# A change to a kernel

A Trainium2 kernel in Tile for eight cores. Each change is traced through the code before it is run; then its result is given, and at the end why.

## The inputs

From the reference program:

~~~python
D_MODEL = 1024
BATCH = 1
SEQ = 256
DEPTH = 2
GRID_W = 64
CTX_LEN = 256
Q_BLOCK = 128
EPS = 1e-6
ROPE_BASE = 10000.0
N_MOD = 6
SC_WIDTH = D_MODEL // 2
SC_IN = 3 * SC_WIDTH
SC_KERNEL = 3
MLA_V = 128
MLA_NOPE = 128
MLA_ROPE = 64
MLA_HEADS = (D_MODEL - SC_WIDTH) // MLA_V
MLA_Q_RANK = 3 * D_MODEL // 8
MLA_KV_RANK = D_MODEL // 4
EVEN_IN = SC_IN + MLA_Q_RANK + MLA_KV_RANK + MLA_ROPE
MLA_SCALE = (MLA_NOPE + MLA_ROPE) ** -0.5
DIFF_WIDTH = 3 * D_MODEL // 4
DIFF_HEAD = 64
DIFF_HEADS = DIFF_WIDTH // (2 * DIFF_HEAD)
DIFF_SCALE = DIFF_HEAD ** -0.5
FNET_WIDTH = D_MODEL - DIFF_WIDTH
FNET_GROUPS = 4
FNET_GROUP_DIM = FNET_WIDTH // FNET_GROUPS
ODD_IN = 3 * DIFF_WIDTH + FNET_WIDTH
D_FF = ((8 * D_MODEL // 3 + 127) // 128) * 128
N_EXPERTS = 8
TOP_K = 2
kernel_name = 'hybrid_diffusion_conv_mla_diffattn_fnet_moe'
_drawn_inputs = setup_float32
def setup_float32(seed: int = 0) -> dict:
    key = jax.random.key(0)
    ks = iter(list(jax.random.split(key, 32)))
    ne, no = (DEPTH + 1) // 2, DEPTH // 2
    D, F, E = D_MODEL, D_FF, N_EXPERTS
    def nrm(shape, std):
        return std * jax.random.normal(next(ks), shape, jnp.float32)
    def gain(shape):
        return 1.0 + nrm(shape, 0.02)
    return {
        'x': nrm((BATCH, SEQ, D), 1.0),
        'c': nrm((BATCH, D), 1.0),
        'ctx': nrm((BATCH, CTX_LEN, D), 1.0),
        'c_ctx': nrm((D,), 1.0),
        'ev_mod_w': nrm((ne, D, N_MOD * D), 0.5 * D ** -0.5),
        'ev_mod_b': nrm((ne, N_MOD * D), 0.02),
        'ev_norm_g': gain((ne, 4, D)),
        'ev_w_in': nrm((ne, D, EVEN_IN), D ** -0.5),
        'ev_conv_w': nrm((ne, SC_KERNEL, SC_WIDTH), SC_KERNEL ** -0.5),
        'ev_q_norm_g': gain((ne, MLA_Q_RANK)),
        'ev_w_uq': nrm((ne, MLA_Q_RANK, MLA_HEADS * (MLA_NOPE + MLA_ROPE)), MLA_Q_RANK ** -0.5),
        'ev_kv_norm_g': gain((ne, MLA_KV_RANK)),
        'ev_w_ukv': nrm((ne, MLA_KV_RANK, MLA_HEADS * (MLA_NOPE + MLA_V)), MLA_KV_RANK ** -0.5),
        'ev_w_out': nrm((ne, D, D), D ** -0.5),
        'ev_ffn_gate': nrm((ne, D, F), D ** -0.5),
        'ev_ffn_up': nrm((ne, D, F), D ** -0.5),
        'ev_ffn_down': nrm((ne, F, D), F ** -0.5),
        'od_mod_w': nrm((no, D, N_MOD * D), 0.5 * D ** -0.5),
        'od_mod_b': nrm((no, N_MOD * D), 0.02),
        'od_norm_g': gain((no, 4, D)),
        'od_w_in': nrm((no, D, ODD_IN), D ** -0.5),
        'od_lambda': nrm((no, 4, DIFF_HEAD), 0.1),
        'od_subln_g': gain((no, 2 * DIFF_HEAD)),
        'od_w_out': nrm((no, D, D), D ** -0.5),
        'od_router': nrm((no, D, E), D ** -0.5),
        'od_exp_gate': nrm((no, E, D, F), D ** -0.5),
        'od_exp_up': nrm((no, E, D, F), D ** -0.5),
        'od_exp_down': nrm((no, E, F, D), F ** -0.5),
    }
def setup_float32(seed=0):
    import zlib
    import numpy as np
    out = dict(_drawn_inputs(seed))
    spreads = {}
    factors = {'ev_q_norm_g': 4.879, 'ev_kv_norm_g': 7.227, 'od_subln_g': 4.159}
    for name, (base, spread) in spreads.items():
        noise = np.random.default_rng([zlib.crc32(name.encode()), seed]).standard_normal(out[name].shape)
        drawn = base * np.exp(spread * noise) if base else spread * noise
        out[name] = __import__('jax').numpy.asarray(drawn.astype(out[name].dtype))
    for name, factor in factors.items():
        out[name] = (out[name] * factor).astype(out[name].dtype)
    return out
def setup_inputs():
    return {k: jnp.asarray(v).astype(jnp.bfloat16) for k, v in setup_float32(0).items()}
~~~

## The kernel

This version passes the check below. Parts that the changes do not touch are left out, as marked.

~~~python
import math
from contextlib import ExitStack
import numpy as np
import ml_dtypes
import concourse.bass as bass
from concourse import mybir
ACT = mybir.ActivationFunctionType
ALU = mybir.AluOpType
AX = mybir.AxisListType
BF = mybir.dt.bfloat16
F32 = mybir.dt.float32
FH = mybir.dt.float16
# ... lines 13 to 17 left out
ds = bass.ds
# ... lines 19 to 30 left out
def _tables():
    t = {}
    p = np.arange(128)
    eye = np.eye(128)
    pair = (p[:, None] % 64 == p[None, :] % 64).astype(float)
    quad = (p[:, None] % 32 == p[None, :] % 32).astype(float)
    onesbd = np.ones((128, 128))
    ltri = (p[:, None] < p[None, :]).astype(float)
    swap = np.zeros((128, 128))
    for i in range(128):
        swap[(i // 64) * 64 + (i + 32) % 64, i] = 1.0
    iota = np.broadcast_to(np.arange(256.0), (128, 256))
    k = np.arange(64)
    ang = 2 * np.pi * np.outer(k, k) / 64
    c64, s64 = np.cos(ang) / 8, np.sin(ang) / 8
    bd = np.zeros((128, 256))
    for g in range(2):
        bd[g * 64:g * 64 + 64, g * 64:g * 64 + 64] = c64
        bd[g * 64:g * 64 + 64, 128 + g * 64:128 + g * 64 + 64] = s64
    sel16 = np.zeros((128, 8, 64))
# ... lines 51 to 59 stand in the diff
    cos, sin = np.cos(a), np.sin(a)
    kp = np.zeros((8, 64, 128))
    for r in range(8):
        kp[r, :32, 0:32] = cos[r * 32:r * 32 + 32]
        kp[r, :32, 32:64] = cos[r * 32:r * 32 + 32]
        kp[r, :32, 64:96] = -sin[r * 32:r * 32 + 32]
        kp[r, :32, 96:128] = sin[r * 32:r * 32 + 32]
        kp[r, 32:, 0:64] = 1.0
    t["kp"] = kp.astype(np.float32)
    cT = np.concatenate([cos.T, cos.T], 0)
    sT = np.concatenate([-sin.T, sin.T], 0)
    qp = np.zeros((2, 64, 2, 128))
# ... lines 72 to 74 left out
    t["qp"] = qp.astype(np.float32)
    t["rd"] = np.concatenate([np.concatenate([cT, cT], 0), np.concatenate([sT, sT], 0)], 1).astype(np.float32)
    kk = np.arange(256)
    ang = 2 * np.pi * np.outer(kk, kk) / 256
    cc, ss = np.cos(ang) / 16, -np.sin(ang) / 16
    dft = np.zeros((8, 128, 2, 2, 32))
    for r in range(8):
        for i in range(2):
            dft[r, :, i, 0] = cc[i * 128:i * 128 + 128, r * 32:r * 32 + 32]
            dft[r, :, i, 1] = ss[i * 128:i * 128 + 128, r * 32:r * 32 + 32]
    t["dft"] = dft.astype(ml_dtypes.bfloat16)
    return t
def kernel(tc, ins, outs):
    nc = tc.nc
    V, S, G, PE, SP = nc.vector, nc.scalar, nc.gpsimd, nc.tensor, nc.sync
    pid = nc.partition_id()
    half = pid % 2
    hd = pid // 2
    own_half = pid // 4
    tb = {k: nc.inline_tensor(v, name="tb_" + k) for k, v in _tables().items()}
    def after(dma, anchor):
        tc.add_manual_dep(dma.ins, anchor.ins.name, mybir.DependencyInfo(mybir.DependencyClass.Sync, mybir.DependencyReason.DATA), reason="pace")
        return dma
    with ExitStack() as es:
        big = es.enter_context(tc.sbuf_pool(name="big", bufs=1))
        sm = es.enter_context(tc.sbuf_pool(name="sm", bufs=1))
# ... lines 101 to 103 left out
        def ps(shape, dt=F32):
            n = 512 if dt == F32 else 1024
            return pp.tile([128, n], dt, name="bank", tag="bank")
        OV1, AW, OV2, CM, LR, LRN = 0, 49152, 94208, 139264, 161280, 27904
        def bt(shape, name, off, dt=BF):
# ... lines 109 to 112 left out
            def tile(self, shape, dt, name):
                n = 4 if dt == F32 else 2
                for d in shape[1:]:
                    n *= d
                n = (n + 31) // 32 * 32
                o = self.o
                self.o += n
                assert self.o <= self.end, (name, self.o - self.end)
                return big.tile(shape, dt, name=name, offset=o)
        la, lc = Arena(AW, 45056), Arena(OV2 + 35840, 9216)
        LH = 14400
        lbe, lbl, lb = Arena(LR, LH), Arena(LR, LH), Arena(LR + LH, LRN - LH)
        m1w = bt([128, 8, 256], "m1w", OV1)
        xin = bt([128, 4, 1024], "xin", OV1 + 4096)
        xn = bt([128, 4, 1024], "xn", OV1 + 12288, FH)
        hT = bt([128, 8, 512], "hT", OV1 + 20480, FH)
        wlow = bt([128, 8, 704], "wlow", OV1 + 28672)
        evr = bt([128, 8, 512], "evr", OV1 + 39936)
        odm = bt([128, 8, 768], "odm", OV2)
        wcv = bt([128, 8, 384], "wcv", OV2 + 12288)
        fg = bt([128, 8, 352], "fg", OV2 + 18432)
        fu = bt([128, 8, 352], "fu", OV2 + 24064)
        fd = bt([128, 3, 1024], "fd", OV2 + 29696)
        com = bt([128, 6144], "com", CM, FH)
        zall = com[:, :].rearrange("p (R f) -> p R f", R=8)
        frv = com[:, 0:4096].rearrange("p (R f) -> p R f", R=8)
        atr = bt([128, 8, 64], "atr", CM + 12288, FH)
# ... lines 140 to 153 stand in the diff
        S.dma_start(out=c2[:, 0, :], in_=ins["c"][0].rearrange("(p k) -> p k", p=128))
        S.dma_start(out=c2[:, 1, :], in_=ins["c_ctx"].rearrange("(p k) -> p k", p=128))
        S.dma_start(out=cf[:], in_=tb["cf"][:, :])
        SP.dma_start(out=m1w[:], in_=ins["ev_mod_w"][0].rearrange("(p k) f -> p k f", p=128)[:, :, ds(pid * 256, 256)])
        xo64 = lbe.tile([64, 1024], BF, name="xo64")
        SP.dma_start(out=xo64[0:32, :], in_=ins["x"][0, ds(pid * 32, 32), :])
        SP.dma_start(out=xo64[32:64, :], in_=ins["ctx"][0, ds(pid * 32, 32), :])
        br = lb.tile([1, 768], BF, name="br")
# ... lines 162 to 168 stand in the diff
        wukv = la.tile([128, 2, 256], BF, name="wukv")
# ... lines 170 to 181 stand in the diff
            after(SP.dma_start(out=wuq[:, :, 0:192], in_=uqr[:, :, ds(hd * 192, 192)]), anchor)
            after(SP.dma_start(out=wuq[:, :, 192:224], in_=uqr[:, :, ds(hd * 192 + 160, 32)]), anchor)
# ... lines 184 to 202 stand in the diff
                for v, t in enumerate((ins["x"], ins["ctx"])):
                    p0 = h * 64 + v * 32
                    after(SP.dma_start(out=xo[p0:p0 + 32, :], in_=t[0, ds(pid * 32, 32), h * 512:h * 512 + 512]), anchor)
        def load_odm(anchor):
            omr = ins["od_mod_w"][0].rearrange("(p k) f -> p k f", p=128)
            for i in range(4):
                after(SP.dma_start(out=odm[:, 2 * i:2 * i + 2], in_=omr[:, 2 * i:2 * i + 2]), anchor)
            after(SP.dma_start(out=brod[:], in_=ins["od_mod_b"][0:1, :]), anchor)
        def load_og(anchor):
            after(SP.dma_start(out=fd[:, 0:2, :], in_=ins["ev_ffn_down"][0, 0:256].rearrange("(k p) f -> p k f", p=128)), anchor)
            after(SP.dma_start(out=fd[0:96, 2, :], in_=ins["ev_ffn_down"][0, 256:352]), anchor)
            for nm, i in (("og1", 1), ("og2", 2), ("og3", 3)):
                t = (lbl if nm != "og3" else sm).tile([128, 256], BF, name=nm)
                for q in range(4):
                    after(SP.dma_start(out=t[q * 32:q * 32 + 32, :], in_=ins["od_norm_g"][0, i:i + 1, q * 256:q * 256 + 256].broadcast_to([32, 256])), anchor)
                ngs[nm] = t
            after(SP.dma_start(out=rob[:], in_=ins["od_router"][0].rearrange("(k p) e -> p k e", p=128)), anchor)
        def load_ffn(anchor):
            after(SP.dma_start(out=fg[:], in_=ins["ev_ffn_gate"][0].rearrange("(k p) f -> p k f", p=128)), anchor)
            after(SP.dma_start(out=fu[:], in_=ins["ev_ffn_up"][0].rearrange("(k p) f -> p k f", p=128)), anchor)
        wgt = [bt([128, 8, 256], f"wg{i}", OV1 + i * 4096) for i in range(11)]
        gr = ins["od_exp_gate"][0, 0].rearrange("(k p) f -> p k f", p=128)
        ur = ins["od_exp_up"][0, 0].rearrange("(k p) f -> p k f", p=128)
        dr = ins["od_exp_down"][0, 0].rearrange("(k p) f -> p k f", p=128)
        def load_wg(i, anchor):
            after(SP.dma_start(out=wgt[i][:], in_=gr[:, :, i * 256:i * 256 + 256]), anchor)
        idh = sm.tile([128, 128], FH, name="idh")
        V.tensor_copy(idh[:], ident)
        ones = sm.tile([1, 32], BF, name="ones")
        V.memset(ones[:], 0.0)
        zer = sm.tile([128, 128], BF, name="zer")
# ... lines 234 to 237 left out
        def rstd(ssum, inv, name, p=128, n=1, lo=0, dep=None):
            ms = wk.tile([128, 4], F32, name="ms")
            m_ = V.tensor_scalar(ms[lo:lo + p, :n], ssum, inv, EPS, ALU.mult, ALU.add)
            if dep is not None:
                after(m_, dep)
            rs = wk.tile([128, 4], F32, name="rs")
            G.tensor_tensor(out=rs[lo:lo + p, :n], in0=ms[lo:lo + p, :n], in1=mhalf[lo:lo + p, :n], op=ALU.pow)
            return rs
        cc_cm = tc.collective(replica_groups=GROUPS, shared_outs=[t[:] for t in (mA, evall, odall, com, atr, cvr, h2a)], sems=8)
        cc = cc_cm.__enter__()
        semi = [0]
        def xchg(cc, out, in_, **pat):
            s = cc.sems[semi[0]]
            semi[0] += 1
            inc = cc.remote_dma_broadcast_einops(out, in_, remote_sem=s, **pat)
            cc.wait_inc(s, inc, acquire=[out])
        AG = dict(repeat="R p f -> S p R f")
        A2A = dict(rearrange="R p S f -> S p R f")
        th = sm.tile([128, 2, 8], F32, name="th")
        anc_th = S.activation(th[:], c2[:], ACT.Tanh, scale=0.5)
        after(S.dma_start(out=rows[0:8, :], in_=ins["ev_norm_g"][0, 0].rearrange("(k p) -> k p", p=128)), anc_th)
        after(S.dma_start(out=rows[11:17:2, :], in_=ins["ev_q_norm_g"][0].rearrange("(k p) -> k p", p=128)), anc_th)
        after(S.dma_start(out=rows[12:16:2, :], in_=ins["ev_kv_norm_g"][0].rearrange("(k p) -> k p", p=128)), anc_th)
        after(S.dma_start(out=rows[8:11, :], in_=ins["ev_conv_w"][0][:, ds(hd * 128, 128)]), anc_th)
        after(S.dma_start(out=rows[17:18, :], in_=ins["od_subln_g"][0:1, :]), anc_th)
        sc_ = sm.tile([128, 2, 8], F32, name="sc_")
        V.scalar_tensor_tensor(sc_[:], th[:], 1.0, c2[:], ALU.add, ALU.mult)
        sl = sm.tile([128, 4, 8], BF, name="sl")
        V.tensor_scalar(sl[:, 0:2], sc_[:], 0.5, None, ALU.mult)
        V.scalar_tensor_tensor(sl[:, 2:4], sc_[:], 0.5, sl[:, 0:2], ALU.mult, ALU.subtract)
        pm = ps([128, 2, 4])
        pmv = pm[:, 0:8].rearrange("p (j v) -> p j v", v=4)
        for j in range(2):
            for k in range(8):
                PE.matmul(pmv[:, j, :], lhsT=m1w[:, k, j * 128:j * 128 + 128], rhs=sl[:, :, k], start=k == 0, stop=False)
            PE.matmul(pmv[:, j, :], lhsT=br[:, j * 128:j * 128 + 128], rhs=ones[:, 0:4], start=False, stop=True)
# ... lines 274 to 280 stand in the diff
        rowT = sm.tile([128, 32], F32, name="rowT")
        V.tensor_copy(rowT[:], prow[:, 0:32])
# ... lines 283 to 289 stand in the diff
        S.activation(jz[0:64, :], xo64[:], ACT.Square, accum_out=so1[:])
        ro = rstd(so1[:], 1.0 / 1024, "own", p=64)
        xnf = lbe.tile([64, 1024], F32, name="xnf")
        V.tensor_scalar(xnf[:], xo64[:], ro[0:64, 0:1], None, ALU.mult)
        pxo = ps([128, 512])
        for k in range(8):
            PE.transpose(pxo[:, k * 64:k * 64 + 64], xnf[:, k * 128:k * 128 + 128], eyef[0:64, 0:64])
        hf = lbe.tile([128, 8, 2, 32], F32, name="hf")
        hhl = lbe.tile([128, 2, 8, 64], FH, name="hhl")
        V.tensor_tensor(hf[:], pxo[:].rearrange("p (k v t) -> p k v t", k=8, v=2), A1[:].unsqueeze(3).broadcast_to([128, 8, 2, 32]), ALU.mult)
        V.tensor_tensor(hf[:], hf[:], mAv[:, 0:8, :].unsqueeze(3).broadcast_to([128, 8, 2, 32]), ALU.add)
        hff = hf[:].rearrange("p k v t -> p k (v t)")
        V.tensor_copy(hhl[:, 0], hff)
        V.tensor_tensor(hhl[:, 1], hff, hhl[:, 0], ALU.subtract)
        pz = ps([128, 512])
        for n_ in range(16):
            k, a = n_ // 2, n_ % 2
            PE.matmul(pz[0:64, 0:384], lhsT=hhl[:, a, k, :], rhs=wlow[:, k, 0:384], start=n_ == 0, stop=n_ == 15)
            PE.matmul(pz[64:128, 0:320], lhsT=hhl[:, a, k, :], rhs=wlow[:, k, 384:704], start=n_ == 0, stop=n_ == 15)
        Z = lb.tile([128, 384], F32, name="Z")
        V.memset(Z[:], 0.0)
        sz = sm.tile([128, 1], F32, name="sz")
# ... lines 312 to 326 stand in the diff
        zf_ = lb.tile([128, 384], F32, name="zf_")
        zs = lb.tile([128, 2, 384], FH, name="zs")
        V.tensor_tensor(zf_[:].rearrange("p (a t) -> p a t", a=6), pzt[:, 0:384].rearrange("p (a t) -> p a t", a=6), rowT[:, 11:17].unsqueeze(2).broadcast_to([128, 6, 64]), ALU.mult)
        V.tensor_copy(zs[:, 0], zf_[:])
        anc_z = V.tensor_tensor(zs[:, 1], zf_[:], zs[:, 0], ALU.subtract)
        xchg(cc, zall, zs[:].rearrange("p a f -> p (a f)"), **AG)
        load_mid(anc_z)
        ss = sm.tile([128, 4], F32, name="ss4")
        for i in range(4):
            junk = junks[i % 2]
            if i % 2 == 0:
# ... lines 338 to 346 stand in the diff
            o = (k % 2) * 512
            for i in range(4):
                PE.transpose(pt[:, o + i * 128:o + i * 128 + 128], xn[:, i, k * 128:k * 128 + 128], idh[:])
            for v in range(2):
                src, dst = pt[:, o + v * 256:o + v * 256 + 256], hT[:, k, v * 256:v * 256 + 256]
                if (2 * k + v) % 5 < 3:
                    e = V.tensor_scalar(dst, src, A1[:, k, v:v + 1], mAv[:, k, v:v + 1], ALU.mult, ALU.add)
# ... lines 354 to 359 stand in the diff
        rof = sm.tile([128, 8, 8], F32, name="rof")
        for c in range(2):
            for v in range(2):
                anc_c0 = (S.copy if c else V.tensor_copy)(zc[:, c, v, :].rearrange("p (R t) -> p R t", R=8), zv[:, :, c, 1, v * 32:v * 32 + 32])
        load_odm(anc_c0)
        load_ffn(anc_c0)
        pq, ppe, pk, pv = ps([128, 256]), ps([64, 512]), ps([128, 512]), ps([128, 512])
        zw = com[:, :].rearrange("p (R a c u t) -> p R a c u t", R=8, a=2, c=3, u=2)
        for n_ in range(6):
            c, a = n_ // 2, n_ % 2
            f = dict(start=n_ == 0, stop=n_ == 5)
            PE.matmul(pq[:, 0:256], lhsT=wuq[:, c, 0:128], rhs=zw[:, ds(half * 4, 4), a, c, 0, :], **f)
        for n_ in range(6):
            c, a = n_ // 2, n_ % 2
            f = dict(start=n_ == 0, stop=n_ == 5)
            PE.matmul(ppe[0:64, 0:256], lhsT=wuq[:, c, 128:192], rhs=zw[:, ds(half * 4, 4), a, c, 0, :], **f)
        for n_ in range(6):
            c, a = n_ // 2, n_ % 2
            f = dict(start=n_ == 0, stop=n_ == 5)
            PE.matmul(ppe[0:64, 256:384], lhsT=wuq[:, c, 192:256], rhs=zw[:, ds(half * 4, 4), a, c, 0, 0:32], **f)
# ... lines 380 to 383 left out
        G.tensor_tensor(out=kpe[:], in0=zw[0:64, :, 0, 2, 1, :].rearrange("p R (v t) -> p v R t", v=2), in1=zw[0:64, :, 1, 2, 1, :].rearrange("p R (v t) -> p v R t", v=2), op=ALU.add)
        kpef = kpe[:].rearrange("p v R t -> p (v R t)")
# ... lines 386 to 390 left out
        V.tensor_copy(qT[:], pq[:, 0:256].rearrange("p (R v t) -> p v R t", R=4, v=2))
        kT = lc.tile([128, 2, 8, 32], F32, name="kT")
        S.copy(kT[:], pk[:].rearrange("p (R v t) -> p v R t", R=8, v=2))
# ... lines 394 to 404 left out
        kTf = kT[:].rearrange("p v R t -> p (v R t)")
        qTf = qT[:].rearrange("p v R t -> p v (R t)")
# ... lines 407 to 410 left out
        def softmax(psrc, n, scale, out):
            mx = wk.tile([128, 1], F32, name="mx")
            V.reduce_max(mx[:], psrc, axis=AX.X)
            V.tensor_scalar(mx[:], mx[:], -scale, None, ALU.mult)
            sm_ = wk.tile([128, 1], F32, name="smx")
            S.activation(out, psrc, ACT.Exp, bias=mx[:], scale=scale, accum_out=sm_[:])
# ... lines 417 to 419 left out
        P = lc.tile([128, 768], FH, name="P")
        for (o, n, src) in ((0, 512, sl_[:]), (512, 256, sc2_[:, 0:256])):
            rc = softmax(src, n, MLA_SCALE, P[:, o:o + n])
            V.tensor_scalar(P[:, o:o + n], P[:, o:o + n], rc[:], None, ALU.mult)
        ppt = ps([128, 768], FH)
        PT = lc.tile([128, 6, 128], FH, name="PT")
# ... lines 426 to 428 left out
        S.copy(PT[:, 4:6].rearrange("p a b -> p (a b)"), ppt[:, 512:768])
        po = ps([128, 256])
        for i in range(4):
            PE.matmul(po[:, 0:128], lhsT=Vt[:, i, :], rhs=PT[:, i, :], start=i == 0, stop=i == 3)
        for i in range(2):
            PE.matmul(po[:, 128:256], lhsT=Vt[:, 2 + i, :], rhs=PT[:, 4 + i, :], start=i == 0, stop=i == 1)
        ats = la.tile([128, 8, 2, 32], FH, name="ats")
        pov = po[:, 0:256].rearrange("p (v R t) -> p R v t", v=2, R=4)
# ... lines 437 to 506 stand in the diff
        py = ps([128, 512])
        for i in range(8):
            if i < 4:
                lh = cvr[:, 2 * i:2 * i + 2, :].rearrange("p a t -> p (a t)")
            else:
# ... lines 512 to 514 left out
        def sumsq_rstd(src, mat, n):
            jk = ps([128, 512])
            s1 = wk.tile([128, 1], F32, name="s1")
            a = S.activation(jk[:, 0:n], src, ACT.Square, accum_out=s1[:])
            pr = ps([128, 1])
            PE.matmul(pr[:, 0:1], lhsT=mat, rhs=s1[:], start=True, stop=True)
            return rstd(pr[:, 0:1], 1.0 / 1024, "n"), a
        def add_norm(py, xres, Gv, mat, n, xname, pool):
# ... lines 523 to 526 left out
            V.scalar_tensor_tensor(x1[:], t[:, 0:n], rs[:, 0:1], xres[:], ALU.mult, ALU.add)
            return x1, a
        def norm_mod(x1, SCv, SHv, mat, n, hdst):
# ... lines 530 to 532 left out
            V.scalar_tensor_tensor(hdst, t[:, 0:n], rs[:, 0:1], SHv[:], ALU.mult, ALU.add)
        def to_T2(h, name):
            pt = ps([128, 512], FH)
            for j in range(4):
                PE.transpose(pt[:, j * 128:j * 128 + 128], h[:, j * 128:j * 128 + 128], idh[:])
            hs = lbl.tile([128, 2, 4, 64], FH, name=name)
            ptv = pt[:, 0:512].rearrange("p (j h t) -> p h j t", j=4, h=2)
            V.tensor_copy(hs[:, 0], ptv[:, 0])
            S.copy(hs[:, 1], ptv[:, 1])
            return hs
        x1, anc_a = add_norm(py[:], xo, G1, pairm, 512, "x1", la)
        h2 = lbl.tile([128, 512], FH, name="h2")
# ... lines 545 to 552 stand in the diff
        for c in range(3):
            w = fw[c]
            pg, pu = ps([128, 512]), ps([128, 512])
            for k in range(8):
                anc_g = PE.matmul(pg[0:w, :], lhsT=fg[:, k, c * 128:c * 128 + w], rhs=h2v[:, :, k, :], start=k == 0, stop=k == 7)
                if c == 0 and k == 0:
                    for i in range(11):
                        load_wg(i, anc_g)
            for k in range(8):
                PE.matmul(pu[0:w, :], lhsT=fu[:, k, c * 128:c * 128 + w], rhs=h2v[:, :, k, :], start=k == 0, stop=k == 7)
            sg = wsg.tile([128, 512], FH, name="sg")
            anc_b = S.activation(sg[0:w, :], pg[0:w, :], ACT.Silu)
            V.tensor_tensor(hid[0:w, c, :], pu[0:w, :], sg[0:w, :], ALU.mult)
        fsd = bt([128, 8, 512], "fsd", OV2, FH)
        fsv = fsd[:].rearrange("p S (j h t) -> p S j h t", j=4, h=2)
        for k in range(8):
# ... lines 569 to 575 left out
            else:
                S.copy(fsv[:, :, k % 4, k // 4, :], pdv)
        xchg(cc, frv, fsd[:], **A2A)
        dm1 = sm.tile([1, 1], F32, name="dm1")
        S.activation(dm1[:], hid[0:1, 2, 511:512], ACT.Exp)
        SH1 = bc2(False, 0, lbl, "SH1")
        SC1 = bc2(False, 1, lbl, "SC1", ngs["og0"], True)
        cc_cm.__exit__(None, None, None)
        l1, l1b = Arena(LR + LH, LRN - LH), Arena(LR, LH)
        lamt = l1.tile([128, 256], BF, name="lamt")
        after(SP.dma_start(out=lamt[:], in_=ins["od_lambda"][0].rearrange("a d -> (a d)").unsqueeze(0).broadcast_to([128, 256])), anc_b)
        rdt = l1.tile([128, 512], F32, name="rdt")
        after(SP.dma_start(out=rdt[:], in_=tb["rd"][:, :]), anc_b)
        dft = l1.tile([128, 2, 2, 32], BF, name="dft")
        after(SP.dma_start(out=dft[:], in_=tb["dft"][ds(pid, 1)].rearrange("o p a b f -> (o p) a b f")), anc_b)
        h1a = bt([128, 8, 512], "h1a", CM + 13824, FH)
        dd_cm = tc.collective(replica_groups=GROUPS, shared_outs=[t[:] for t in (h1a,)], sems=1)
        cc = dd_cm.__enter__()
# ... lines 594 to 599 left out
        for j in range(4):
            for R in range(8):
                anc_f = PE.matmul(pf[:, j * 128:j * 128 + 128], lhsT=frr[:, R, j, :], rhs=ident, start=R == 0, stop=R == 7)
                if j == 0 and R == 0:
                    wqkv = bt([128, 8, 384], "wqkv", OV2 + 18432)
# ... lines 605 to 615 left out
        at1 = bt([128, 8, 32], "at1", CM, FH)
# ... lines 617 to 620 left out
        cc = ee_cm.__enter__()
        semi[0] = 0
        OG1 = bc4(2, "OG1", ngs["og1"])
        OSH2 = bc4(3, "OSH2")
        OSC2 = bc4(4, "OSC2", ngs["og2"], True)
        OG2 = bc4(5, "OG2", ngs["og3"])
        x2q = l1b.tile([128, 256], F32, name="x2q")
        for q in range(4):
            e = (V, G)[q % 2]
# ... lines 630 to 637 left out
        V.tensor_scalar(nlam[:], lw[:, 3:4], lw[:, 2:3], -LAM_INIT, ALU.subtract, ALU.add)
        gsub = sm.tile([128, 1], F32, name="gsub")
        V.tensor_scalar(gsub[:], rowT[:, 17:18], 1.0 - LAM_INIT, None, ALU.mult)
        V.tensor_copy(rof[:], rob[:])
        def warm(n, lh, rh):
            sb_ = ps([128, 512])
            for _ in range(n):
                PE.matmul(sb_[:], lhsT=lh, rhs=rh, start=True, stop=True)
        h1f = h1s[:].rearrange("p h j t -> p (h j t)")
        warm(8, h1f[:, 0:128], h1f)
# ... lines 648 to 657 stand in the diff
                for i in range(4):
# ... lines 659 to 677 stand in the diff
        V.tensor_tensor(qT1[:], ra[:, 0].rearrange("p R t -> p (R t)"), rb[:, 0].rearrange("p R t -> p (R t)"), ALU.add)
        V.tensor_tensor(kT1[:, :, 0, :], ra[:, 1], rb[:, 1], ALU.add)
        S.copy(kT1[:, :, 1, :], pk1v[:, :, 1, :])
        kT1f = kT1[:].rearrange("p R v t -> p (R v t)")
        for i in range(4):
            for k in range(8):
                for g in range(2):
                    PE.matmul(pv1[g * 64:g * 64 + 64, i * 128:i * 128 + 128], lhsT=h1v[:, 2 * i + g, k, :], rhs=wqkv[:, k, 256:384], start=k == 0, stop=k == 7)
        Vt1 = l1.tile([128, 4, 128], FH, name="Vt1")
        S.copy(Vt1[:].rearrange("p a b -> p (a b)"), pv1[:])
        on = l1.tile([128, 2, 128], F32, name="on")
# ... lines 689 to 696 left out
        for n_ in range(4):
            qt, m = n_ // 2, n_ % 2
            e = l1b.tile([128, 512], FH, name=f"e{m}{qt}")
# ... lines 700 to 702 left out
            dg = l1b.tile([128, 128], FH, name=f"dg{n_}")
# ... lines 704 to 706 left out
        for c in range(2):
            for k in range(8):
                PE.matmul(pfz[:, c * 256:c * 256 + 256], lhsT=wfn[:, k, c * 128:c * 128 + 128], rhs=h1v[:, :, k, 0:32], start=k == 0, stop=k == 7)
        zf = l1.tile([128, 2, 256], FH, name="zf")
# ... lines 711 to 756 left out
        norm_mod(x3, OSC2, OSH2, quadm, 256, h3[:])
        h3b = l1.tile([128, 256], BF, name="h3b")
        S.copy(h3b[:], h3[:])
        h3s = bt([16, 2, 1032], "h3s", CM + 17792)
        p3 = ps([128, 256])
        for j in range(2):
            PE.transpose(p3[:, j * 128:j * 128 + 128], h3[:, j * 128:j * 128 + 128], eyef)
# ... lines 764 to 775 left out
        V.tensor_tensor(gd[:, 0], m8[:, :, 1], m8[:, :, 0], ALU.subtract)
        anc_e = S.activation(gd[:, 1], gd[:, 0], ACT.Exp)
        V.tensor_scalar(gd[:, 2], gd[:, 1], 1.0, None, ALU.add)
# ... lines 779 to 784 left out
            V.tensor_scalar(gb[:, a, :], lg[:, a, :], m8[:, a, 1:2], gd[:, 1, a:a + 1], ALU.is_equal, ALU.mult)
        anc_s = V.tensor_tensor(h3s[:, :, 1024:1032], ga[:], gb[:], ALU.add)
        for a in range(2):
            for g in range(2):
                pe_ = ps([128, 512])
# ... lines 790 to 796 stand in the diff
        for t in pgs + mb:
            after(PE.matmul(t[:], lhsT=zer[:], rhs=cb[:, 0:512], start=True, stop=True), anc_s)
        hs = bt([128, 8, 256], "hs", CM + 13824)
        msd = bt([128, 8, 256], "msd", CM + 17920)
        dm2 = sm.tile([1, 1], F32, name="dm2")
        S.activation(dm2[:], h3s[0:1, 1, 1031:1032], ACT.Silu)
        wdt = [bt([128, 2, 1024], f"wd{i}", OV2 + i * 4096) for i in range(11)]
        for i in range(4):
            after(SP.dma_start(out=wdt[i][:], in_=dr[:, 2 * i:2 * i + 2, :]), anc_k)
        mo = Arena(LR, LRN)
        mo2 = Arena(LR + 16384, 8192)
# ... lines 808 to 814 stand in the diff
        ppos = ps([128, 8])
        for i in range(2):
            PE.matmul(ppos[:, 2:3], lhsT=onesbd, rhs=mk[:, i:i + 1], start=i == 0, stop=i == 1)
        PE.matmul(ppos[:, 0:2], lhsT=ltri, rhs=mk[:], start=True, stop=False)
        PE.matmul(ppos[:, 1:2], lhsT=onesbd, rhs=mk[:, 0:1], start=False, stop=True)
        cnt = sm.tile([128, 1], mybir.dt.int32, name="cnt")
        V.tensor_scalar(cnt[:], ppos[:, 2:3], 1.0, 2.0, ALU.add, ALU.max)
# ... lines 822 to 827 left out
        V.scalar_tensor_tensor(posm[:], ppos[:, 0:2], 1.0, mk[:], ALU.add, ALU.mult)
        V.tensor_scalar(posm[:], posm[:], -1.0, None, ALU.add)
        sel = mo.tile([128, 2, 256], BF, name="sel")
        selg = mo.tile([128, 2, 256], BF, name="selg")
        for g in range(2):
            V.tensor_scalar(sel[:, g, :], iota, posm[:, g:g + 1], None, ALU.is_equal)
# ... lines 834 to 836 left out
        for q in range(4):
            (V.tensor_copy if q % 2 else S.copy)(hs[:, 2 * q:2 * q + 2, :].rearrange("p a b -> p (a b)"), pgs[q][:])
        for g in range(2):
            G.tensor_scalar(selg[:, g, :], sel[:, g, :], ge[:, g:g + 1], 1.0, ALU.mult, ALU.mult)
        sgt = mo.tile([128, 2, 256], BF, name="sgt")
        hm = mo.tile([128, 22, 256], BF, name="hm")
        for f in range(22):
            pb_ = mb[f % 3]
            pg, pu = pb_[:, 0:256], pb_[:, 256:512]
# ... lines 846 to 904 left out
~~~

## The check

Each version is built for the chip and then run in the instruction-level simulator with its race detector on. The run must end, and the outputs must be finite and agree with the reference within bounds. A version can fail by a data race, a semaphore race, a deadlock, NaN or inf, wrong values, a read of memory that it has not written, or a refusal by the build. The simulator fills memory that was never written with NaN and refuses most reads of bytes that still belong to an earlier tile. Tile gives a tile its slot at its first write; tiles of one tag take their slots in the order in which the code first writes them, while other ready work may be reordered; a deadlock over slots is found when the kernel is built. The race detector takes semaphore waits and drains, with what follows from them, as order. Queue order serves between TensorE's matmuls and transposes, except in the row-tile case below; on another engine it does not order a compute instruction's write after an earlier compute instruction's read, whatever the distance. It also counts as data races, when nothing orders them, two engines on one PSUM bank and 32-partition quadrant, reads included; two matmuls from different row tiles of one tiling mode into one bank and quadrant; and two Pool instructions in which different Q7 cores both read or both write the same 16 partitions, the cores being counted from each operand's start partition. A wait on an engine's compute instruction covers its earlier compute instructions. Most reads of SBUF or PSUM bytes last written under another tensor's name are refused, padding included.

## Change 1, to the kernel above

~~~diff
--- before.py
+++ after.py
@@ -51,9 +51,9 @@
     for r in range(8):
         sel16[4 * r:4 * r + 4:2, r, :32] = 1
         sel16[4 * r + 1:4 * r + 4:2, r, 32:] = 1
-    t["cb"] = np.concatenate([eye, swap, iota, bd, sel16.reshape(128, 512)], 1).astype(ml_dtypes.bfloat16)
+    t["cb"] = np.concatenate([eye, swap, iota, bd, sel16.reshape(128, 512), onesbd, ltri], 1).astype(ml_dtypes.bfloat16)
     rd = np.where(p < 64, 1.0 / 384, 1.0 / 256)[:, None]
-    t["cf"] = np.concatenate([pair, quad, onesbd, ltri, eye, rd, np.full((128, 8), -0.5)], 1).astype(np.float32)
+    t["cf"] = np.concatenate([pair, quad, eye, rd, np.full((128, 8), -0.5)], 1).astype(np.float32)
     inv = 10000.0 ** (-np.arange(16) / 16.0)
     tok = np.arange(256)
     a = np.concatenate([(tok // 64)[:, None] * inv, (tok % 64)[:, None] * inv], 1)
@@ -140,14 +140,15 @@
         cvr = bt([128, 8, 32], "cvr", CM + 13312, FH)
         h2a = bt([128, 8, 512], "h2a", CM + 13824, FH)
         mA = sm.tile([128, 8, 4], F32, name="mA")
-        evall = sm.tile([32, 2, 512], BF, name="evall")
-        odall = sm.tile([32, 2, 768], BF, name="odall")
-        cb = sm.tile([128, 1280], BF, name="cb")
-        cf = sm.tile([128, 649], F32, name="cf")
+        evall = sm.tile([32, 512], FH, name="evall")
+        odall = sm.tile([32, 768], FH, name="odall")
+        cb = sm.tile([128, 1536], BF, name="cb")
+        cf = sm.tile([128, 393], F32, name="cf")
         ident, swap, iota, bd = cb[:, 0:128], cb[:, 128:256], cb[:, 256:512], cb[:, 512:768]
         sel16 = cb[0:32, 768:1280].rearrange("p (r j) -> p r j", r=8)
-        pairm, quadm, onesbd, ltri, eyef = (cf[:, i * 128:i * 128 + 128] for i in range(5))
-        rdim, mhalf = cf[:, 640:641], cf[:, 641:649]
+        pairm, quadm, eyef = (cf[:, i * 128:i * 128 + 128] for i in range(3))
+        onesbd, ltri = cb[:, 1280:1408], cb[:, 1408:1536]
+        rdim, mhalf = cf[:, 384:385], cf[:, 385:393]
         c2 = sm.tile([128, 2, 8], BF, name="c2")
         rows = lb.tile([32, 128], BF, name="rows")
         V.memset(rows[:], 1.0)
@@ -162,7 +163,7 @@
         SP.dma_start(out=br[:, 0:256], in_=ins["ev_mod_b"][0:1, ds(pid * 256, 256)])
         SP.dma_start(out=cb[:], in_=tb["cb"][:, :])
         winr = ins["ev_w_in"][0].rearrange("(k p) f -> p k f", p=128)
-        for k in range(0, 4, 2):
+        for k in range(0, 8, 2):
             SP.dma_start(out=wlow[:, k:k + 2], in_=winr[:, k:k + 2, 1536:2240])
         kp = lb.tile([128, 128], F32, name="kp")
         wuq = la.tile([128, 3, 256], BF, name="wuq")
@@ -170,12 +171,12 @@
         qp = lb.tile([64, 2, 128], F32, name="qp")
         rob = sm.tile([128, 8, 8], BF, name="rob")
         def load_early(anchor):
-            for k in range(4, 8, 2):
-                after(SP.dma_start(out=wlow[:, k:k + 2], in_=winr[:, k:k + 2, 1536:2240]), anchor)
             after(SP.dma_start(out=kp[64:128, :], in_=tb["kp"][ds(pid, 1)].rearrange("o p f -> (o p) f")), anchor)
             xsrc = [(ins["x"], 0), (ins["x"], 128), (ins["ctx"], 0), (ins["ctx"], 128)]
             for i, (t, o) in enumerate(xsrc):
                 after(SP.dma_start(out=xin[:, i, :], in_=t[0, o:o + 128, :]), anchor)
+            after(SP.dma_start(out=evr[:], in_=ins["ev_mod_w"][0].rearrange("(p k) f -> p k f", p=128)[:, :, ds(pid * 512 + 2048, 512)]), anchor)
+            after(SP.dma_start(out=br[:, 256:768], in_=ins["ev_mod_b"][0:1, ds(pid * 512 + 2048, 512)]), anchor)
             for j in (2, 1, 0):
                 after(SP.dma_start(out=wcv[:, :, j * 128:j * 128 + 128], in_=winr[:, :, ds(hd * 128 + j * 512, 128)]), anchor)
             uqr = ins["ev_w_uq"][0].rearrange("(c p) f -> p c f", p=128)
@@ -184,19 +185,17 @@
             after(SP.dma_start(out=wuq[:, :, 224:256], in_=uqr[:, :, ds(hd * 192 + 128, 32)]), anchor)
             after(SP.dma_start(out=wukv[:], in_=ins["ev_w_ukv"][0].rearrange("(c p) f -> p c f", p=128)[:, :, ds(hd * 256, 256)]), anchor)
             after(SP.dma_start(out=qp[:], in_=tb["qp"][ds(half, 1)].rearrange("o p a f -> (o p) a f")), anchor)
-            after(SP.dma_start(out=evr[:], in_=ins["ev_mod_w"][0].rearrange("(p k) f -> p k f", p=128)[:, :, ds(pid * 512 + 2048, 512)]), anchor)
-            after(SP.dma_start(out=br[:, 256:768], in_=ins["ev_mod_b"][0:1, ds(pid * 512 + 2048, 512)]), anchor)
+            for nm, key, i in (("ng1", "ev_norm_g", 1), ("ng2", "ev_norm_g", 2), ("ng3", "ev_norm_g", 3), ("og0", "od_norm_g", 0)):
+                t = la.tile([128, 512], BF, name=nm)
+                for h in range(2):
+                    after(SP.dma_start(out=t[h * 64:h * 64 + 64, :], in_=ins[key][0, i:i + 1, h * 512:h * 512 + 512].broadcast_to([64, 512])), anchor)
+                ngs[nm] = t
         ngs = {}
         wout = la.tile([128, 8, 1024], BF, name="wout0")
         xo = la.tile([128, 512], BF, name="xo")
         brod = lb.tile([1, 768], BF, name="brod")
         def load_mid(anchor):
             wr = ins["ev_w_out"][0].rearrange("(k p) f -> p k f", p=128)
-            for nm, key, i in (("ng1", "ev_norm_g", 1), ("ng2", "ev_norm_g", 2), ("ng3", "ev_norm_g", 3), ("og0", "od_norm_g", 0)):
-                t = la.tile([128, 512], BF, name=nm)
-                for h in range(2):
-                    after(SP.dma_start(out=t[h * 64:h * 64 + 64, :], in_=ins[key][0, i:i + 1, h * 512:h * 512 + 512].broadcast_to([64, 512])), anchor)
-                ngs[nm] = t
             for i in range(4):
                 after(SP.dma_start(out=wout[:, 2 * i:2 * i + 2], in_=wr[:, 2 * i:2 * i + 2]), anchor)
             for h in range(2):
@@ -274,7 +273,6 @@
         m1s = sm.tile([128, 4], F32, name="m1s")
         V.tensor_copy(m1s[:].rearrange("p (j v) -> p j v", v=2), pmv[:, :, 0:2])
         anc_m = V.tensor_tensor(m1s[:].rearrange("p (j v) -> p j v", v=2), m1s[:].rearrange("p (j v) -> p j v", v=2), pmv[:, :, 2:4], ALU.add)
-        load_early(anc_m)
         xchg(cc, mA[:], m1s[:], **AG)
         prow = ps([128, 32], BF)
         PE.transpose(prow[:, 0:32], rows[:], ident[0:32, 0:32])
@@ -283,7 +281,20 @@
         mAv = mA[:].rearrange("p R (j v) -> p (R j) v", v=2)
         A1 = sm.tile([128, 8, 2], F32, name="A1")
         for v in range(2):
-            V.scalar_tensor_tensor(A1[:, :, v], mAv[:, 8:16, v], 1.0, rowT[:, 0:8], ALU.add, ALU.mult)
+            anc_A = V.scalar_tensor_tensor(A1[:, :, v], mAv[:, 8:16, v], 1.0, rowT[:, 0:8], ALU.add, ALU.mult)
+        load_early(anc_A)
+        def mods_nat(w, ncol, bias, pool, name):
+            dst = pool.tile([4, ncol], FH, name=name)
+            for o in range(0, ncol, 512):
+                n = min(512, ncol - o)
+                pt = ps([4, 512])
+                for k in range(8):
+                    PE.matmul(pt[0:4, 0:n], lhsT=sl[:, :, k], rhs=w[:, k, o:o + n], start=k == 0, stop=False)
+                PE.matmul(pt[0:4, 0:n], lhsT=ones[:, 0:4], rhs=bias[:, o:o + n], start=False, stop=True)
+                S.copy(dst[:, o:o + n], pt[0:4, 0:n])
+            return dst
+        evs = mods_nat(evr, 512, br[:, 256:768], sm, "evs")
+        xchg(cc, evall[:], evs[:], repeat="R p f -> S (R p) f")
         junks = [lbe.tile([128, 1024], BF, f"junk{i}") for i in range(2)]
         jz = junks[0]
         so1 = sm.tile([64, 1], F32, name="so1")
@@ -312,15 +323,15 @@
         jz = ps([128, 512])
         S.activation(jz[0:64, 0:384], pz[0:64, 0:384], ACT.Square, accum_out=sz[0:64, :])
         S.activation(jz[64:128, 0:256], pz[64:128, 0:256], ACT.Square, accum_out=sz[64:128, :])
-        rz = rstd(sz[:], rdim, "z")
-        anc_rz = V.tensor_scalar(Z[0:64, :], pz[0:64, 0:384], rz[0:64, 0:1], None, ALU.mult)
-        S.activation(Z[64:128, 0:256], pz[64:128, 0:256], ACT.Copy, scale=rz[64:128, 0:1])
         r1 = lb.tile([128, 64], F32, name="r1")
         r2 = lb.tile([128, 64], F32, name="r2")
         V.tensor_tensor(r1[64:128, :], pz[64:128, 256:320], kp[64:128, 0:64], ALU.mult)
         V.tensor_tensor(r2[64:128, 0:32], pz[64:128, 288:320], kp[64:128, 64:96], ALU.mult)
         V.tensor_tensor(r2[64:128, 32:64], pz[64:128, 256:288], kp[64:128, 96:128], ALU.mult)
         V.tensor_tensor(Z[64:128, 256:320], r1[64:128, :], r2[64:128, :], ALU.add)
+        rz = rstd(sz[:], rdim, "z")
+        anc_rz = V.tensor_scalar(Z[0:64, :], pz[0:64, 0:384], rz[0:64, 0:1], None, ALU.mult)
+        S.activation(Z[64:128, 0:256], pz[64:128, 0:256], ACT.Copy, scale=rz[64:128, 0:1])
         pzt = ps([128, 384])
         for c in range(3):
             PE.transpose(pzt[:, c * 128:c * 128 + 128], Z[:, c * 128:c * 128 + 128], eyef)
@@ -338,9 +349,12 @@
                 S.activation(junk[:], xin[:, i, :], ACT.Square, accum_out=ss[:, i:i + 1])
             else:
                 V.scalar_tensor_tensor(junk[:], xin[:, i, :], 1.0, xin[:, i, :], ALU.mult, ALU.mult, accum_out=ss[:, i:i + 1])
-        rs4 = rstd(ss[:, 0:4], 1.0 / 1024, "x", n=4, dep=anc_rz)
+        rs4 = rstd(ss[:, 0:4], 1.0 / 1024, "x", n=4)
         for i in range(4):
-            V.tensor_scalar(xn[:, i, :], xin[:, i, :], rs4[:, i:i + 1], None, ALU.mult)
+            if i % 2 == 0:
+                S.activation(xn[:, i, :], xin[:, i, :], ACT.Copy, scale=rs4[:, i:i + 1])
+            else:
+                G.tensor_scalar(xn[:, i, :], xin[:, i, :], rs4[:, i:i + 1], 1.0, ALU.mult, ALU.mult)
         for k in range(8):
             if k % 2 == 0:
                 pt = ps([128, 2, 512], FH)
@@ -354,6 +368,55 @@
                 else:
                     e = S.activation(dst, src, ACT.Identity, bias=mAv[:, k, v:v + 1], scale=A1[:, k, v:v + 1])
                 after(e, anc_z)
+        def modv(d, src, ng, plus1):
+            if ng is None:
+                S.copy(d, src)
+            elif plus1:
+                V.scalar_tensor_tensor(d, src, 1.0, ng, ALU.add, ALU.mult)
+            else:
+                V.tensor_tensor(d, src, ng, ALU.mult)
+        def bc2(ev, m, pool, name, ng=None, plus1=False):
+            pt = ps([128, 512])
+            for u in range(1 if ev else 2):
+                for h in range(2):
+                    c = 2 * m + h
+                    o = pt[h * 64:h * 64 + 64, :]
+                    if ev:
+                        PE.matmul(o, lhsT=sel16[:, c, :], rhs=evall[:], start=True, stop=True)
+                    else:
+                        e = 2 * c + u
+                        PE.matmul(o[:, u * 256:u * 256 + 256], lhsT=sel16[:, e // 3, :], rhs=odall[:, (e % 3) * 256:(e % 3) * 256 + 256], start=True, stop=True)
+            d = pool.tile([128, 512], F32, name=name)
+            modv(d[:], pt[:], ng and ng[:], plus1)
+            return d
+        def bc4(m, name, ng=None, plus1=False):
+            pt = ps([128, 256])
+            for q in range(4):
+                e = 4 * m + q
+                PE.matmul(pt[q * 32:q * 32 + 32, 0:256], lhsT=sel16[:, e // 3, 0:32], rhs=odall[:, (e % 3) * 256:(e % 3) * 256 + 256], start=True, stop=True)
+            d = sm.tile([128, 256], F32, name=name)
+            modv(d[:], pt[:, 0:256], ng and ng[:], plus1)
+            return d
+        G1 = bc2(True, 0, la, "G1", ngs["ng1"])
+        SH2 = bc2(True, 1, la, "SH2")
+        SC2 = bc2(True, 2, la, "SC2", ngs["ng2"], True)
+        G2 = bc2(True, 3, la, "G2", ngs["ng3"])
+        pb, pc, pu = ps([128, 256]), ps([128, 256]), ps([128, 256])
+        for j, pt in ((2, pu), (1, pc), (0, pb)):
+            for k in range(8):
+                PE.matmul(pt[:, 0:256], lhsT=wcv[:, k, j * 128:j * 128 + 128], rhs=hT[:, k, ds(half * 256, 256)], start=k == 0, stop=k == 7)
+        us = lb.tile([128, 256], F32, name="us")
+        S.copy(us[:], pu[:, 0:256])
+        cu = lb.tile([128, 258], F32, name="cu")
+        V.memset(cu[:], 0.0)
+        V.tensor_tensor(cu[:, 1:257], pc[:, 0:256], us[:], ALU.mult)
+        cv = lb.tile([128, 256], F32, name="cv")
+        V.tensor_scalar(cv[:], cu[:, 1:257], rowT[:, 9:10], None, ALU.mult)
+        V.scalar_tensor_tensor(cv[:], cu[:, 0:256], rowT[:, 8:9], cv[:], ALU.mult, ALU.add)
+        V.scalar_tensor_tensor(cv[:], cu[:, 2:258], rowT[:, 10:11], cv[:], ALU.mult, ALU.add)
+        cvs = la.tile([128, 8, 32], FH, name="cvs")
+        V.tensor_tensor(cvs[:].rearrange("p s t -> p (s t)"), cv[:], pb[:, 0:256], ALU.mult)
+        xchg(cc, cvr[:], cvs[:], **A2A)
         zv2 = zall.rearrange("p R (a c u t) -> p a R c u t", a=2, c=3, u=2)
         zv = zv2[:, 0]
         zc = la.tile([128, 2, 2, 256], BF, name="zc")
@@ -437,70 +500,6 @@
         V.tensor_copy(ats[:, 0:4], pov)
         S.copy(ats[:, 4:8], pov)
         xchg(cc, atr[:], ats[:].rearrange("p s v t -> p s (v t)"), **A2A)
-        pb, pc, pu = ps([128, 256]), ps([128, 256]), ps([128, 256])
-        for j, pt in ((2, pu), (1, pc), (0, pb)):
-            for k in range(8):
-                PE.matmul(pt[:, 0:256], lhsT=wcv[:, k, j * 128:j * 128 + 128], rhs=hT[:, k, ds(half * 256, 256)], start=k == 0, stop=k == 7)
-        us = lb.tile([128, 256], F32, name="us")
-        S.copy(us[:], pu[:, 0:256])
-        cu = lb.tile([128, 258], F32, name="cu")
-        V.memset(cu[:], 0.0)
-        V.tensor_tensor(cu[:, 1:257], pc[:, 0:256], us[:], ALU.mult)
-        cv = lb.tile([128, 256], F32, name="cv")
-        V.tensor_scalar(cv[:], cu[:, 1:257], rowT[:, 9:10], None, ALU.mult)
-        V.scalar_tensor_tensor(cv[:], cu[:, 0:256], rowT[:, 8:9], cv[:], ALU.mult, ALU.add)
-        V.scalar_tensor_tensor(cv[:], cu[:, 2:258], rowT[:, 10:11], cv[:], ALU.mult, ALU.add)
-        cvs = la.tile([128, 8, 32], FH, name="cvs")
-        V.tensor_tensor(cvs[:].rearrange("p s t -> p (s t)"), cv[:], pb[:, 0:256], ALU.mult)
-        xchg(cc, cvr[:], cvs[:], **A2A)
-        def mods_nat(w, ncol, bias, name):
-            dst = lbl.tile([4, 2, ncol], BF, name=name)
-            for o in range(0, ncol, 512):
-                n = min(512, ncol - o)
-                pt = ps([4, 512])
-                for k in range(8):
-                    PE.matmul(pt[0:4, 0:n], lhsT=sl[:, :, k], rhs=w[:, k, o:o + n], start=k == 0, stop=False)
-                PE.matmul(pt[0:4, 0:n], lhsT=ones[:, 0:4], rhs=bias[:, o:o + n], start=False, stop=True)
-                V.tensor_copy(dst[:, 0, o:o + n], pt[0:4, 0:n])
-                V.tensor_tensor(dst[:, 1, o:o + n], pt[0:4, 0:n], dst[:, 0, o:o + n], ALU.subtract)
-            return dst
-        evs = mods_nat(evr, 512, br[:, 256:768], "evs")
-        xchg(cc, evall[:], evs[:], repeat="R p a f -> S (R p) a f")
-        def modv(d, src, ng, plus1):
-            if ng is None:
-                S.copy(d, src)
-            elif plus1:
-                V.scalar_tensor_tensor(d, src, 1.0, ng, ALU.add, ALU.mult)
-            else:
-                V.tensor_tensor(d, src, ng, ALU.mult)
-        def bc2(ev, m, pool, name, ng=None, plus1=False):
-            pt = ps([128, 512])
-            for u in range(1 if ev else 2):
-                for a in range(2):
-                    for h in range(2):
-                        c = 2 * m + h
-                        o = pt[h * 64:h * 64 + 64, :]
-                        if ev:
-                            PE.matmul(o, lhsT=sel16[:, c, :], rhs=evall[:, a, :], start=a == 0, stop=a == 1)
-                        else:
-                            e = 2 * c + u
-                            PE.matmul(o[:, u * 256:u * 256 + 256], lhsT=sel16[:, e // 3, :], rhs=odall[:, a, (e % 3) * 256:(e % 3) * 256 + 256], start=a == 0, stop=a == 1)
-            d = pool.tile([128, 512], F32, name=name)
-            modv(d[:], pt[:], ng and ng[:], plus1)
-            return d
-        def bc4(m, name, ng=None, plus1=False):
-            pt = ps([128, 256])
-            for q in range(4):
-                e = 4 * m + q
-                for a in range(2):
-                    PE.matmul(pt[q * 32:q * 32 + 32, 0:256], lhsT=sel16[:, e // 3, 0:32], rhs=odall[:, a, (e % 3) * 256:(e % 3) * 256 + 256], start=a == 0, stop=a == 1)
-            d = sm.tile([128, 256], F32, name=name)
-            modv(d[:], pt[:, 0:256], ng and ng[:], plus1)
-            return d
-        G1 = bc2(True, 0, la, "G1", ngs["ng1"])
-        SH2 = bc2(True, 1, la, "SH2")
-        SC2 = bc2(True, 2, la, "SC2", ngs["ng2"], True)
-        G2 = bc2(True, 3, la, "G2", ngs["ng3"])
         atx = la.tile([128, 4, 1, 64], FH, name="atx")
         anc_t = V.tensor_copy(atx[:], atr[:].rearrange("p (h o) t -> p h o t", o=2)[:, :, ds(own_half, 1), :])
         load_og(anc_t)
@@ -545,8 +544,8 @@
         norm_mod(x1, SC2, SH2, pairm, 512, h2[:])
         h2s = to_T2(h2, "h2s")
         xchg(cc, h2a[:], h2s[:].rearrange("p h j t -> p (h j t)"), **AG)
-        ods = mods_nat(odm, 768, brod, "ods")
-        xchg(cc, odall[:], ods[:], repeat="R p a f -> S (R p) a f")
+        ods = mods_nat(odm, 768, brod, lbl, "ods")
+        xchg(cc, odall[:], ods[:], repeat="R p f -> S (R p) f")
         h2v = h2a[:].rearrange("p R (k t) -> p R k t", k=8)
         hid = la.tile([128, 3, 512], FH, name="hid")
         fw = (128, 128, 96)
@@ -648,10 +647,9 @@
         h1v = h1a[:].rearrange("p R (k t) -> p R k t", k=8)
         pq1, pk1, pv1 = ps([128, 256]), ps([128, 512]), ps([128, 512])
         for k in range(8):
-            PE.matmul(pk1[:], lhsT=wqkv[:, k, 128:256], rhs=h1v[:, :, k, :], start=k == 0, stop=k == 7)
-        for k in range(8):
-            anc_h = PE.matmul(pq1[:, 0:256], lhsT=wqkv[:, k, 0:128], rhs=h1v[:, :, k, 0:32], start=k == 0, stop=k == 7)
+            e_ = PE.matmul(pk1[:], lhsT=wqkv[:, k, 128:256], rhs=h1v[:, :, k, :], start=k == 0, stop=k == 7)
             if k == 0:
+                anc_h = e_
                 wout1 = bt([128, 8, 1024], "wout1", OV2 + 28672)
                 wut = [bt([128, 8, 256], f"wu{i}", AW + i * 4096) for i in range(11)]
                 wr1 = ins["od_w_out"][0].rearrange("(k p) f -> p k f", p=128)
@@ -659,19 +657,22 @@
                     after(SP.dma_start(out=wout1[:, 2 * i:2 * i + 2], in_=wr1[:, 2 * i:2 * i + 2]), anc_h)
                 for i in range(8):
                     after(SP.dma_start(out=wut[i][:], in_=ur[:, :, i * 256:i * 256 + 256]), anc_h)
+        for k in range(8):
+            PE.matmul(pq1[:, 0:256], lhsT=wqkv[:, k, 0:128], rhs=h1v[:, :, k, 0:32], start=k == 0, stop=k == 7)
         qk = l1.tile([128, 2, 8, 32], FH, name="qk")
         pq1v = pq1[:, 0:256].rearrange("p (R t) -> p R t", R=8)
         pk1v = pk1[:].rearrange("p (R v t) -> p R v t", R=8, v=2)
+        psw = ps([128, 512])
+        S.copy(qk[:, 1], pk1v[:, :, 0, :])
+        PE.matmul(psw[:, 256:512], lhsT=swap, rhs=qk[:, 1].rearrange("p R t -> p (R t)"), start=True, stop=True)
         S.copy(qk[:, 0], pq1v)
-        S.copy(qk[:, 1], pk1v[:, :, 0, :])
-        psw = ps([128, 512])
-        PE.matmul(psw[:], lhsT=swap, rhs=qk[:].rearrange("p a R t -> p (a R t)"), start=True, stop=True)
+        PE.matmul(psw[:, 0:256], lhsT=swap, rhs=qk[:, 0].rearrange("p R t -> p (R t)"), start=True, stop=True)
         ra = l1b.tile([128, 2, 8, 32], F32, name="ra")
         rb = l1b.tile([128, 2, 8, 32], F32, name="rb")
         cosv = rdt[:, 0:256].rearrange("p (R t) -> p R t", R=8)
+        V.tensor_tensor(ra[:, 1], pk1v[:, :, 0, :], cosv, ALU.mult)
         V.tensor_tensor(ra[:, 0], pq1v, cosv, ALU.mult)
-        V.tensor_tensor(ra[:, 1], pk1v[:, :, 0, :], cosv, ALU.mult)
-        for j in range(2):
+        for j in (1, 0):
             V.tensor_tensor(rb[:, j].rearrange("p R t -> p (R t)"), psw[:, j * 256:j * 256 + 256], rdt[:, 256:512], ALU.mult)
         qT1 = l1.tile([128, 256], FH, name="qT1")
         kT1 = l1.tile([128, 8, 2, 32], FH, name="kT1")
@@ -790,7 +791,7 @@
                 for q in range(2):
                     o = (2 * g + q) * 32 + a * 16
                     PE.matmul(pe_[0:16, q * 256:q * 256 + 256], lhsT=ident[:, o:o + 16], rhs=h3b[:], start=True, stop=True)
-                after((S.copy if g else V.tensor_copy)(h3s[:, a, g * 512:g * 512 + 512], pe_[0:16, :]), anc_e if g else anc_s)
+                after((S.copy if g or a else V.tensor_copy)(h3s[:, a, g * 512:g * 512 + 512], pe_[0:16, :]), anc_e if g or a else anc_s)
         xchg(cc, h3r[:], h3s[:], repeat="R p a f -> S (R p) a f")
         pgs = [ps([128, 512]) for _ in range(4)]
         mb = [ps([128, 512]) for _ in range(3)]
@@ -808,7 +809,7 @@
         NS = 256
         ge = sm.tile([128, 2], F32, name="ge")
         V.tensor_copy(ge[:], h3r[:, :, 1024:1032][:, :, ds(pid, 1)].rearrange("p r o -> p (r o)"))
-        mk = sm.tile([128, 2], F32, name="mk")
+        mk = sm.tile([128, 2], BF, name="mk")
         anc_r = V.tensor_scalar(mk[:], ge[:], 0.0, None, ALU.is_gt)
         for i in range(4, 11):
             after(SP.dma_start(out=wdt[i][:], in_=dr[:, 2 * i:2 * i + 2, :]), anc_r)
~~~

### Trace

1. Hunks in order.
 - Tables: `cb` gains `onesbd, ltri` in bf16 (1280 to 1536 columns). `cf` loses both (649 to 393).
 - Tiles: `evall`, `odall` become single fp16 planes. Slices of `cf` and `cb` are renumbered.
 - Loads: all of `wlow` goes up front. `load_early` takes `evr`, `br`, the `ng*` rows, and runs after `anc_A`.
 - `mods_nat` moves up with a pool argument; the `evall` exchange becomes second.
 - The rope part of `Z` moves before `rz`. `rs4` loses its dependency; `xn` goes to S and G.
 - `bc2`/`bc4`/G1..G2 and the conv with its `cvr` exchange move before MLA attention.
 - `ods` becomes fp16 in `lbl`.
 - `pk1` precedes `pq1`, `anc_h` moves, and the `psw` matmul is split.
 - `h3s` copies shift to S; `mk` becomes bf16.

2. Table offsets. In `cf`: pair 0:128, quad 128:256, eye 256:384, rd at 384, -0.5 at 385:393. These match `range(3)` and `cf[:, 384:385], cf[:, 385:393]`. In `cb`: 128+128+256+256+512 = 1280, then onesbd 1280:1408 and ltri 1408:1536. Both tiles are filled whole by one DMA each, so no byte is left unwritten.

3. Are the operand dtypes legal for `ppos`? `lhsT=onesbd, rhs=mk[:, i:i + 1]` is now bf16 on both sides, as is `ltri` with `mk`. Entries are 0 or 1, products are summed in fp32 PSUM, and counts up to 256 are exact. `V.scalar_tensor_tensor(posm[:], ppos[:, 0:2], 1.0, mk[:], ...)` has one PSUM tensor and one SBUF tensor, within the Trainium skill's PSUM page limit of one PSUM input. Any use of `onesbd` in left-out lines cannot be seen.

4. fp16 against bf16 in `PE.matmul(o, lhsT=sel16[:, c, :], rhs=evall[:], start=True, stop=True)`: both are 2-byte, and the build already accepts that pair in `lhsT=wuq[...]` with `rhs=zw[...]`. K is 32 from partition 0, so there is one row tile. Halves h=0 and h=1 write partitions 0:64 and 64:128. For the odd layer, u=0 and u=1 write columns 0:256 and 256:512 of one bank, each with start. The Trainium skill's PSUM page says `first_mm` clears bits and not data, and nothing accumulates afterwards, so both halves stand.

5. Does dropping the second plane break values? `sel16` sums rows 4r+v and 4r+2+v, so the split of c stays summed. Rounding each row to fp16 gives about 2^-12 relative error, the size of the rounding already in `h2` and `hT`. `OSC2` and `OSH2` feed the router, so a near-tie could flip an expert. The logit error is about 1e-4, so a flip among 256 tokens is unlikely but not excluded.

6. Who writes `evr`, `br[:, 256:768]`, and when? `load_early(anc_A)` is called before `evs = mods_nat(evr, ...)`, so the DMAs are traced first. `anc_A` needs `mA` and `rowT`, neither of which needs `evr`. `ngs = {}` is assigned before that call, and ng1, ng2, ng3, og0 are filled before `bc2(True, 0, la, "G1", ngs["ng1"])`. `wlow` pairs 0,2,4,6 cover k=0..7.

7. Semaphores. `sems=8`, one per exchange: mA 0, evall 1, zall 2, cvr 3, atr 4, h2a 5, odall 6, frv 7. That is eight, each used once, in one order on all cores. `evs[:]` is [4,512], and `repeat="R p f -> S (R p) f"` gives 32 rows, the shape of `evall`.

8. Can a remote write hit live data? cvr occupies CM+13312..13824, com ends at CM+12288, atr at 13312, and h2a starts at 13824. An earlier cvr therefore touches nothing of zall. The frv write over com still comes after h2a has been received from every core, and each sender's h2 depends on its attention having read zall.

9. Pool and ACT `xn`. `G.tensor_scalar(xn[:, i, :], xin[:, i, :], rs4[:, i:i + 1], 1.0, ...)` uses SBUF only, 128 partitions from 0, so core k keeps its own 16 partitions. i=0,2 run on S and i=1,3 on G, filling all four. `S.activation(... ACT.Copy, scale=rs4...)` has the form already used for Z. Tile orders G's `pow` before G's read of `rs4`.

10. Z rope on V before `rz`: V reads pz[64:128] while S squares the same bank. Tile's bank tracker serializes two engines on one bank within a tensor. Z[64:128,256:320] and S's Z[64:128,0:256] are disjoint, and `V.memset(Z[:], 0.0)` comes first.

11. PSUM slots. Order is pm, prow, evs bank, pxo, pz, jz, pzt, four pt banks, four bc2 banks, pu, pc, pb, pq and on. Each bank's readers depend only on earlier tiles: conv needs hT, rowT and wcv, and bc2 needs evall. hT waits on `anc_z`, which is earlier. No cycle appears.

12. Space and overlays. sm: evall -1024, odall -1536, cb +512, cf -1024, evs +1024, a fall. la keeps its sum. lbl loses evs (2048) and half of ods (1536), so its later tiles slide down: og1 is now at LR+0, og2 at LR+512. Does l1b then collide? `x2q` is at offset 0 if it is the first l1b tile, and covers og1 and og2. Their readers `OG1 = bc4(2, "OG1", ngs["og1"])` and `OSC2` precede `x2q`, so the release comes first. A longer-lived l1b tile written before OG1 (lines 605 to 615) would wait on og1's release. With bank order that could close a cycle. Those lines are left out, so this stays open.

13. `psw`: V reads follow both matmuls in code. The second start, over columns 0:256, clears bits only, and columns 256:512 keep their data. `anc_h` is now the first pk1 matmul. wout1 starts at OV2+28672, and wqkv ends at OV2+24576, so they are disjoint. The wut overlays on la wait for la's releases, whose printed readers are all earlier.

14. `h3s`: a=0,g=0 on V, the other three on S after `anc_e`, which is traced before. All columns 0:1024 for both a are written, then 1024:1032 by `anc_s`.

15. Weighing: no printed line yields a certain fault. The riskiest new access is the slide of og1 and og2 under l1b. For the printed `x2q` it is closed by OG1 and OSC2 coming before it; a left-out tile there could make it a slot deadlock. Router flips rank next. The forecast is a pass.

Verdict before the run: it passes the check (chance of passing: 68 in 100).

### Result

The version passed the check.

## Why change 1 passed

A near version read memory that it had not written, or went out of bounds:

~~~text
concourse.bass_interp.WorkerFailure: Worker process crashed during simulation: 1 (exit code 1), 2 (exit code 1), 3 (exit code 1), 4 (exit code 1), 6 (exit code 1), 7 (exit code 1)
Worker 1 raised RuntimeError: Attempt to read data for sbuf tensor evr_121 (id: 11) accessed memory that's uninitialized
(The other workers' errors are in this exception's `raised`, and on stderr.)
~~~

From that version to this one:

~~~diff
--- before.py
+++ after.py
@@ -275,4 +275,13 @@
         anc_m = V.tensor_tensor(m1s[:].rearrange("p (j v) -> p j v", v=2), m1s[:].rearrange("p (j v) -> p j v", v=2), pmv[:, :, 2:4], ALU.add)
         xchg(cc, mA[:], m1s[:], **AG)
+        prow = ps([128, 32], BF)
+        PE.transpose(prow[:, 0:32], rows[:], ident[0:32, 0:32])
+        rowT = sm.tile([128, 32], F32, name="rowT")
+        V.tensor_copy(rowT[:], prow[:, 0:32])
+        mAv = mA[:].rearrange("p R (j v) -> p (R j) v", v=2)
+        A1 = sm.tile([128, 8, 2], F32, name="A1")
+        for v in range(2):
+            anc_A = V.scalar_tensor_tensor(A1[:, :, v], mAv[:, 8:16, v], 1.0, rowT[:, 0:8], ALU.add, ALU.mult)
+        load_early(anc_A)
         def mods_nat(w, ncol, bias, pool, name):
             dst = pool.tile([4, ncol], FH, name=name)
@@ -287,13 +296,4 @@
         evs = mods_nat(evr, 512, br[:, 256:768], sm, "evs")
         xchg(cc, evall[:], evs[:], repeat="R p f -> S (R p) f")
-        prow = ps([128, 32], BF)
-        PE.transpose(prow[:, 0:32], rows[:], ident[0:32, 0:32])
-        rowT = sm.tile([128, 32], F32, name="rowT")
-        V.tensor_copy(rowT[:], prow[:, 0:32])
-        mAv = mA[:].rearrange("p R (j v) -> p (R j) v", v=2)
-        A1 = sm.tile([128, 8, 2], F32, name="A1")
-        for v in range(2):
-            anc_A = V.scalar_tensor_tensor(A1[:, :, v], mAv[:, 8:16, v], 1.0, rowT[:, 0:8], ALU.add, ALU.mult)
-        load_early(anc_A)
         junks = [lbe.tile([128, 1024], BF, f"junk{i}") for i in range(2)]
         jz = junks[0]
~~~

The change most easily breaks where the modulation product moves up. `mods_nat` reads `evr` and `br[:, 256:768]`, and both are filled only inside `load_early`. Tile builds dependencies in the order in which the code writes instructions, so a read traced before its DMA has no writer to wait for.

This version keeps the order right. `anc_A` is formed from `mA` and `rowT`, then `load_early(anc_A)` traces the DMAs into `evr` and `br`, and only then comes `evs = mods_nat(evr, 512, br[:, 256:768], sm, "evs")`. No cycle arises, since `anc_A` needs neither `evr` nor the `evall` exchange. The kernel before the change also had the loads first, through `load_early(anc_m)`.

The near version has the same lines, but with `mods_nat` and the `evall` exchange ahead of the block that ends in `load_early(anc_A)`. The matmul with `rhs=w[:, k, o:o + n]` therefore reads `evr` before any write, and the message names that tile: "sbuf tensor evr_121 ... accessed memory that's uninitialized". Only worker 1's error is printed; the others likely failed at the same read. That such a read fails the check comes from the message and the check's text.

On a chip. No chip run of this version is shown, and a pass in the simulator leaves that open.

The trace in hindsight. The forecast was right. Step 6 decided it: it found `load_early(anc_A)` traced before `mods_nat` and `anc_A` independent of `evr`; the near version reverses that tracing order. The "then" in step 14 is not the order of writing: `anc_s` is traced before the four copies, and nothing turns on it. Recounted: eight exchanges for `sems=8`; `cf` ends at 393 and `cb` at 1536; `wqkv` ends at OV2+24576.

Step 12 left a slot cycle open on lines left out; the pass settles that none is found at build. Step 5's logit error of about 1e-4 was a guess; the pass shows that the outputs stay within bounds on these inputs. Step 15 named the slide of `og1` and `og2` as the riskiest access, while the near run's failure lay at the place closed in step 6.

To carry over. When a computation is moved earlier in a Tile kernel, check that the call which traces the DMA into each of its operands still stands ahead of it in the code, and that the anchor of that DMA does not need the moved result.
